# A change to a kernel

A Trainium2 kernel in raw Bass. Each change is traced through the code before it is run; then its result is given, and at the end why.

## The inputs

From the reference program:

~~~python
D_MODEL = 2048
BATCH = 1
SEQ = 256
DEPTH = 1
DEC_BATCH = 8
DEC_SEQ = 4
PAST_LEN = 2048
PAGE_SIZE = 128
MIX_WIDTH = D_MODEL
GLA_WIDTH = MIX_WIDTH // 2
GLA_HEADS = 4
GLA_DV = GLA_WIDTH // GLA_HEADS
GLA_DK = GLA_DV // 2
GLA_GATE_RANK = 16
GLA_TAU = 16.0
GLA_CHUNK = 16
MOBA_WIDTH = MIX_WIDTH - GLA_WIDTH
MOBA_HEADS = 8
MOBA_DH = MOBA_WIDTH // MOBA_HEADS
MOBA_BLOCK = 256
MOBA_TOPK = 3
MOBA_QBLOCK = 16
PEER_HEADS = 8
PEER_NKEYS = 128
PEER_EXPERTS = PEER_NKEYS * PEER_NKEYS
PEER_TOPK = 16
PEER_QDIM = 128
PEER_TOKEN_BLOCK = 128
PLE_DIM = 256
RMS_EPS = 1e-6
IN_WIDTHS = (GLA_HEADS * GLA_DK, GLA_HEADS * GLA_DK, GLA_WIDTH, GLA_WIDTH, GLA_GATE_RANK,
             MOBA_WIDTH, MOBA_WIDTH, MOBA_WIDTH)
IN_TOTAL = sum(IN_WIDTHS)
kernel_name = 'hymba_gla_moba_peer_decode_step'
_drawn_inputs = setup_inputs
def setup_inputs(seed: int = 0) -> dict:
    key = jax.random.key(seed)
    ks = jax.random.split(key, 24)
    n_pages = PAST_LEN // PAGE_SIZE
    n_used = DEC_BATCH * n_pages
    n_phys = n_used + (n_used + 3) // 4
    D = D_MODEL
    gla_k = GLA_HEADS * GLA_DK
    def nrm(k, shape, s=1.0):
        return s * jax.random.normal(k, shape, jnp.float32)
    return {
        'x_prompt': nrm(ks[0], (BATCH, SEQ, D)),
        'x_sample': nrm(ks[1], (DEC_BATCH, DEC_SEQ, D)),
        'cache_k': nrm(ks[2], (DEPTH, n_phys, PAGE_SIZE, MOBA_HEADS, MOBA_DH)),
        'cache_v': nrm(ks[3], (DEPTH, n_phys, PAGE_SIZE, MOBA_HEADS, MOBA_DH)),
        'state_gla': nrm(ks[4], (DEPTH, DEC_BATCH, GLA_HEADS, GLA_DK, GLA_DV)),
        'page_table': jax.random.permutation(ks[5], n_phys)[:n_used].reshape(DEC_BATCH, n_pages).astype(jnp.int32),
        'p_prompt': nrm(ks[6], (DEPTH, BATCH, SEQ, PLE_DIM)),
        'p_sample': nrm(ks[7], (DEPTH, DEC_BATCH, DEC_SEQ, PLE_DIM)),
        'g_mix': 1.0 + nrm(ks[8], (DEPTH, D), 0.1),
        'w_in': nrm(ks[9], (DEPTH, D, IN_TOTAL), D ** -0.5),
        'w_gate_up': nrm(ks[10], (DEPTH, GLA_GATE_RANK, gla_k), GLA_GATE_RANK ** -0.5),
        'b_gate': nrm(ks[11], (DEPTH, gla_k), 0.1),
        'g_gla_out': 1.0 + nrm(ks[12], (DEPTH, GLA_DV), 0.1),
        'w_out': nrm(ks[13], (DEPTH, MIX_WIDTH, D), MIX_WIDTH ** -0.5),
        'g_ffn': 1.0 + nrm(ks[14], (DEPTH, D), 0.1),
        'w_peer_q': nrm(ks[15], (DEPTH, D, PEER_HEADS * PEER_QDIM), D ** -0.5),
        'peer_sub_keys': nrm(ks[16], (DEPTH, PEER_HEADS, 2, PEER_NKEYS, PEER_QDIM // 2), (PEER_QDIM // 2) ** -0.5),
        'peer_u': nrm(ks[17], (DEPTH, PEER_EXPERTS, D), D ** -0.5),
        'peer_v': nrm(ks[18], (DEPTH, PEER_EXPERTS, D), PEER_HEADS ** -0.5),
        'w_ple_gate': nrm(ks[19], (DEPTH, D, D), D ** -0.5),
        'w_ple_proj': nrm(ks[20], (DEPTH, PLE_DIM, D), PLE_DIM ** -0.5),
        'g_final': 1.0 + nrm(ks[21], (D,), 0.1),
    }
def setup_inputs(seed=0):
    import zlib
    import numpy as np
    out = dict(_drawn_inputs(seed))
    spreads = {}
    factors = {}
    for name, (base, spread) in spreads.items():
        noise = np.random.default_rng([zlib.crc32(name.encode()), seed]).standard_normal(out[name].shape)
        drawn = base * np.exp(spread * noise) if base else spread * noise
        out[name] = __import__('jax').numpy.asarray(drawn.astype(out[name].dtype))
    for name, factor in factors.items():
        out[name] = (out[name] * factor).astype(out[name].dtype)
    return out
~~~

## The kernel

This version passes the check below. Parts that the changes do not touch are left out, as marked.

~~~python
from contextlib import ExitStack
import numpy as np
import concourse.bass as bass
from concourse import mybir
F32 = mybir.dt.float32
I32 = mybir.dt.int32
U32 = mybir.dt.uint32
ALU = mybir.AluOpType
ACT = mybir.ActivationFunctionType
AX = mybir.AxisListType
P = 128
D = 2048
KT = D // P
T = 256
DB, TQ = 8, 4
TS = DB * TQ
N = T + TS
# ... lines 18 to 20 left out
GH, GDK, GDV = 4, 128, 256
MH, DH = 8, 128
RANK = 16
PH, PK, PKEYS = 8, 16, 128
NEXP = PKEYS * PKEYS
HK = PH * PK
# ... lines 27 to 29 left out
LOW = -3e38
SCALE = float(DH) ** -0.5
QG, KG, RG, VG, VM, QM, KM = 0, 4, 8, 16, 24, 32, 40
OT = VG
NIN = 48
NMO = 24
GT3 = (NIN - NMO) // DB
NOUT, NPQ, NPLE = 16, 8, 16
SLOTS = 4
WT = KT * P
# ... lines 40 to 46 stand in the diff
NCONST = 12
class Link:
    def __init__(self, eng, sem):
        self.eng, self.sem, self.n, self.turn, self.per = eng, sem, 0, None, 0
    def count(self):
        return self.n if self.turn is None else self.turn * self.per + self.n
    def __call__(self, ins):
        self.n += 1
        ins.then_inc(self.sem, 1)
        self.eng.wait_ge(self.sem, self.count())
    def enter(self, turn, per):
        self.turn, self.per, self.first = turn, per, self.n
    def leave(self, turns):
        assert self.n - self.first == self.per, (self.n - self.first, self.per)
        self.n = self.first + turns * self.per
        self.turn = None
def program(nc, A, O):
    ctx = ExitStack()
    with ctx:
        def sb(name, shape, dt=F32):
            return ctx.enter_context(nc.sbuf_tensor(name, shape, dt))
        def sem(name):
            return ctx.enter_context(nc.semaphore(name))
        xT = sb("xT", [P, KT, N])
        aT = sb("aT", [P, KT, N])
        wring = sb("wring", [P, SLOTS, WS])
        big = sb("big", [P, 28160])
        ident = sb("ident", [P, P])
        ones = sb("ones", [P, P])
        masks = sb("masks", [P, len(LEVELS), P])
        subk = sb("subk", [P, PH, PKEYS])
# ... lines 78 to 96 left out
        flata = aT[:, :, :].rearrange("p k n -> p (k n)")
# ... lines 98 to 101 left out
        st = states[:, :, :].rearrange("p s c -> p (s c)")
        gatt, gatt_s, gatt_top = st[:, 0:1024], st[0:TS, 1024:1152], st[:, 1152:1664]
        gtmp, gtmp_s = st[:, 1664:2688], st[0:TS, 2688:2816]
        gsp = flata[:, 0:GH * GDV]
        pdist = flata[:, 2304:2688]
        pbias = [flata[:, 2688 + i * 384:3072 + i * 384] for i in range(2)]
        pprob = [flata[:, 3456 + i * 384:3840 + i * 384] for i in range(2)]
        kflat = big[:, NIN * N + 3 * D:NIN * N + 3 * D + 8 * 1024]
# ... lines 110 to 118 left out
        rows = late[:, 2880:3072]
        rowpair = [rows[:, i * TS:(i + 1) * TS] for i in range(2)]
        rowof = [rows[:, (2 + i) * TS:(3 + i) * TS] for i in range(4)]
        torows = late[0:TS, 3072:3072 + 3 * P]
        alike = st[:, 720:720 + P]
        qpad = st[:, 0:MH * 36]
# ... lines 125 to 132 stand in the diff
        o += 3 * P
        hid = big[:, o:o + 3 * P]
        o += 3 * P
        eidx = big[:, o:o + 3 * P].bitcast(U32)
        o += 3 * P
        coef = big[:, o:o + 3 * P]
        o += 3 * P
# ... lines 140 to 158 stand in the diff
        r0 = o
        two = big[:, r0:r0 + 2 * P].rearrange("p (s k) -> p s k", k=P)
        r0 += 2 * P
        half = big[:, r0:r0 + 32].rearrange("p (s k) -> p s k", k=16)
        r0 += 32
        halfi = big[:, r0:r0 + 32].bitcast(U32).rearrange("p (s k) -> p s k", k=16)
        r0 += 32
        halff = big[:, r0:r0 + 32].rearrange("p (s k) -> p s k", k=16)
        r0 += 32
        cand = big[:, r0:r0 + 256]
        r0 += 256
        onehot = big[:, r0:r0 + 512].rearrange("p (s k i) -> p s k i", k=16, i=16)
        r0 += 512
        top1 = big[:, r0:r0 + 16]
        r0 += 16
        pos1 = big[:, r0:r0 + 16].bitcast(U32)
        r0 += 16
        posi = big[:, r0:r0 + 32].bitcast(U32).rearrange("p (s k) -> p s k", k=16)
        r0 += 32
        posf = big[:, r0:r0 + 32].rearrange("p (s k) -> p s k", k=16)
        r0 += 32
        exf = big[:, r0:r0 + 48].rearrange("p (s k) -> p s k", k=16)
        r0 += 48
        iota16 = big[:, r0:r0 + 16]
# ... lines 183 to 191 stand in the diff
        sub_ = subk[:, :, :].rearrange("p h k -> p (h k)")
        gate = [sub_[:, i * T:(i + 1) * T] for i in range(2)]
# ... lines 194 to 200 stand in the diff
        wz = wring[:, 0, WT:WT + KT * RANK].rearrange("p (k r) -> p k r", r=RANK)
        zT = st[0:RANK, 0:N]
        wgu = st[0:RANK, 512:1024]
        ps = ctx.enter_context(nc.psum_tensor("ps", [P, 8, 512], F32))
        epsc = small[:, 20:21]
        def sems(text):
            return [sem(n) for n in text.split()]
        subk_in = sem("subk_in")
        const_in, x_again, late_in, ple_in = sems("const_in x_again late_in ple_in")
        x_in = [sem(f"x_in{q}") for q in range(4)]
        sums_done, attn_in, gproj_free, gbank_free = sems("sums_done attn_in gproj_free gbank_free")
        gproj_in = [sem(f"gproj_in{j}") for j in range(GT3)]
        w_in = [sem(f"w_in{k}") for k in range(SLOTS)]
        w_slots_free = sem("w_slots_free")
        banks_free = sem("banks_free")
        ones_set, eps_set = sems("ones_set eps_set")
        squares, sum_sq, roots, normed, y_ready = sems("squares sum_sq roots normed y_ready")
        sq_added, emb_mm, emb_out = sems("sq_added emb_mm emb_out")
        z_done, z_out, gate_mm, gate_out, loga_ln = sems("z_done z_out gate_mm gate_out loga_ln")
        vt_done, vt_out = sems("vt_done vt_out")
        exps_in, exps_out = sems("exps_in exps_out")
        lev_in, lev_mm, lev_out = sems("lev_in lev_mm lev_out")
        kend_in, kexp_out, kend_t, kend_out = sems("kend_in kexp_out kend_t kend_out")
        og_mm, og_out, gs_mm, gs_out = sems("og_mm og_out gs_mm gs_out")
        state_in = [sem(f"state_in{i}") for i in range(2)]
        state_out, states_gone, vb_done, state_mm, state_new = sems("state_out states_gone vb_done state_mm state_new")
        og_sq, og_ssum, og_rt, silu_done, og_done = sems("og_sq og_ssum og_rt silu_done og_done")
        pb_done, pq_mm, pq_s, pe_done, pp_done, pt_mm, pt_out, po_mm, po_out = sems(
            "pb_done pq_mm pq_s pe_done pp_done pt_mm pt_out po_mm po_out")
        k_in = [sem(f"k_in{i}") for i in range(2)]
        v_in = [sem(f"v_in{i}") for i in range(4)]
        k_free, v_free = sems("k_free v_free")
        qp_done, qk_done, sc_out, sx_done, rden_done, pT_mm, pT_out, pv_done, so_out, sot_mm, sot_out = sems(
# ... lines 234 to 246 stand in the diff
        dve_own, act_own, stored, kv_stored, waits_over = sems("dve_own act_own stored kv_stored waits_over")
        HS_OUT, HST_MM, HST_OUT, GATES_MM, GATES_OUT, HS_NEW, HS_SQ, SS_MM, SS_OUT, YS_READY = range(1, 11)
        block = ctx.enter_context(nc.Block())
        TT = [(0, P), (P, P), (T, TS)]
        NG = NPG // 4
        W_OUT, W_PQ = NMO // SLOTS, (NMO + NOUT) // SLOTS
        n_pages = A["kT"].shape[0]
        tile_of = lambda j: min(j // P, 2)
        turns = NU // UNITS
        heads = 2 * PH
        tops = [0, 1]
        for i in range(1, heads):
            tops += [i + 1] * (i + 1 < heads) + [heads + i - 1] * (i <= PH)
        exps = []
        for i in range(heads):
            exps += [i] + [heads + i - 2] * (2 <= i <= PH + 1)
# ... lines 263 to 265 left out
        def _(sp):
            consts = ((ident[:, :], A["ident"]), (masks[:, :, :], A["masks"]),
# ... lines 268 to 271 left out
            for dst, src in consts:
                sp.dma_start(dst, src).then_inc(const_in, 16)
            def weights(turn, width, src, first):
                for k in range(SLOTS):
                    sp.wait_ge(w_slots_free, (turn + first) * SLOTS + k + 1)
                    sp.dma_start(wring[:, k, 0:width], src[bass.ds(turn * SLOTS + k, 1), :, :]
                                 .rearrange("a p w -> p (a w)")).then_inc(w_in[k], 16)
            def k_pages(b, *groups):
                for g in groups:
                    sp.wait_ge(k_free, b * NG + g + 1)
                    for pg in range(4):
                        page = sp.value_load(pages[0:1, bass.ds(b * NPG + g * 4 + pg, 1)], min_val=0, max_val=n_pages - 1)
                        sp.dma_start(kring[:, (g % 2) * 4 + pg, :, :].rearrange("p h k -> p (h k)"),
                                     A["kT"][bass.ds(page, 1), :, :].rearrange("a p c -> p (a c)")).then_inc(k_in[g % 2], 16)
            def v_pages(b, *pairs):
                for g in pairs:
                    sp.wait_ge(v_free, b * 2 * NG + g + 1)
                    for pg in range(2):
                        page = sp.value_load(pages[0:1, bass.ds(b * NPG + g * 2 + pg, 1)], min_val=0, max_val=n_pages - 1)
                        sp.dma_start(vring[(g % 4) * 2 + pg],
                                     A["v"][bass.ds(page, 1), :, :].rearrange("a p c -> p (a c)")).then_inc(v_in[g % 4], 16)
# ... lines 293 to 296 left out
            with sp.Fori(0, NMO // SLOTS) as i:
                for k in range(SLOTS):
                    sp.wait_ge(w_slots_free, i * SLOTS + k + 1)
                    sp.dma_start(wring[:, k, 0:WT], A["w_in"][bass.ds(i * SLOTS + k + NIN - NMO, 1), :, :]
                                 .rearrange("a p w -> p (a w)")).then_inc(w_in[k], 16)
# ... lines 302 to 304 left out
            for dst, src in ((sbias, "sbias"), (sown, "sown"), (rows, "rows"), (torows, "torows"), (alike, "alike")):
                sp.dma_start(dst, A[src]).then_inc(attn_in, 16)
            for j in range(GT3):
                sp.wait_ge(w_slots_free, NMO + j + 1)
                gla_weights(0, j)
            sp.wait_ge(w_slots_free, NMO + SLOTS)
            k_pages(0, 2, 3)
            sp.wait_ge(vt_out, 6)
            for t, (lo, n) in enumerate(TT):
                sp.dma_start(O["v_new"][lo:lo + n, :], vnat[0:n, t, 1024:2048]).then_inc(kv_stored, 16)
# ... lines 315 to 337 left out
            with sp.Fori(0, DB - 2) as b:
# ... lines 339 to 341 left out
            sp.wait_ge(gproj_free, NIN - NMO + GT3)
            sp.dma_start(pdist, A["pdist"]).then_inc(late_in, 16)
            sp.wait_ge(v_free, DB * 2 * NG + 4)
            sp.dma_start(subk[:, :, :], A["subk"]).then_inc(subk_in, 16)
            weights(0, WT, A["w_out"], W_OUT)
            sp.wait_ge(gs_out, 1)
            sp.dma_start(O["s_prompt"], gsp).then_inc(kv_stored, 16)
            sp.wait_ge(kv_stored, 16 * 5)
            sp.wait_ge(og_done, 8)
# ... lines 351 to 358 stand in the diff
                sp.dma_start(pnat[k], A["w_pp"][:, k, :]).then_inc(ple_in, 16)
            sp.dma_start(gfins, A["g_fins"]).then_inc(ple_in, 16)
            sp.dma_start(alike2, A["alike"]).then_inc(ple_in, 16)
            for j in range(NPLE):
                if j == 1:
                    sp.wait_ge(emb_mm, NPLE + 1)
                if 3 <= j < 3 + UR:
                    sp.wait_ge(u_read, NU - UR + (j - 3) + 1)
                if j == 3 + UR:
                    sp.wait_ge(u_read, NU)
                if j > 3 + UR:
                    sp.wait_ge(pe_units, NU - VR + (j - 4 - UR) + 1)
                sp.dma_start(wple[j], A["w_ple"][j, :, :]).then_inc(wple_in[j][0], 16)
# ... lines 372 to 378 left out
        def _(pool):
            pool.memset(ones[:, :], 1.0).then_inc(ones_set, 1)
            def state_load(b, par):
                pool.dma_start(gstate[par], A["s0"][bass.ds(b, 1), :, :].rearrange("a p c -> p (a c)")).then_inc(state_in[par], 16)
# ... lines 383 to 397 left out
            pool.memset(small[:, 21:22], 0.0).then_inc(states_gone, 1)
            def gather_u(j):
# ... lines 400 to 403 left out
                if j >= UR:
                    pool.wait_ge(u_read, j - UR + 1)
                then_plain(pool)
                pool.indirect_dma_start(uring[j % UR], None, A["u"],
                                        bass.IndirectOffsetOnAxis(ap=eidx[:, j:j + 1], axis=0)).then_inc(u_in[j % UR], 16)
            def gather_v(j):
                before = j - VR
                if before >= 0:
                    pool.wait_ge(pe_units, before + 1)
                then_plain(pool)
                pool.indirect_dma_start(vring2[j % VR], None, A["vt"],
# ... lines 415 to 423 stand in the diff
        @block.scalar
        def _(act):
            own = Link(act, act_own)
            for q in range(4):
                act.dma_start(xT[:, 4 * q:4 * q + 4, :], A["xT"][:, 4 * q:4 * q + 4, :]).then_inc(x_in[q], 16)
            def root(n):
                act.wait_ge(sum_sq, n)
                act.activation(rstd[:, :], ps[:, 7, 0:N], ACT.Sqrt, bias=epsc, scale=1.0 / D).then_inc(roots, 1)
            def copy_out(i, first, dst):
                for k in range(SLOTS):
                    act.wait_ge(w_slots_free, (i + first) * SLOTS + k + 1 + SLOTS)
                    act.activation(dst[:, bass.ds(i * SLOTS + k, 1), :].rearrange("p a n -> p (a n)"), ps[:, k, 0:N],
                                   ACT.Copy).then_inc(banks_free, 1)
            def values_out(q0):
                for t, (lo, n) in enumerate(TT):
                    for q in range(2):
                        m = 6 * (q0 == 0) + 2 * t + q
                        act.wait_ge(vt_done, m + 1)
                        act.activation(vnat[0:n, t, (q0 + q) * 512:(q0 + q + 1) * 512], ps[0:n, m % 4, :], ACT.Copy).then_inc(vt_out, 1)
# ... lines 443 to 448 left out
            act.activation(zT, ps[0:RANK, 6, 0:N], ACT.Copy).then_inc(z_out, 1)
# ... lines 450 to 461 left out
            def gla_out(b, j):
                act.wait_ge(gproj_free, b * GT3 + j + 1 + GT3)
                act.activation(proj[:, bass.ds(b * GT3 + j, 1), :].rearrange("p a n -> p (a n)"), ps[:, 3, 0:N], ACT.Copy).then_inc(gbank_free, 1)
            with act.Fori(0, DB) as b:
# ... lines 466 to 471 left out
                act.activation(sprobT, ps[:, 4, :], ACT.Copy).then_inc(pT_out, 1)
                act.activation(sownT, ps[0:TS, 5, 0:TS], ACT.Copy).then_inc(pT_out, 1)
# ... lines 474 to 476 left out
                act.activation(so[:, 0:512], ps[:, 6, :], ACT.Copy, scale=small[:, 18:19]).then_inc(so_out, 1)
                act.activation(so[:, 512:1024], ps[:, 7, :], ACT.Copy, scale=small[:, 18:19]).then_inc(so_out, 1)
# ... lines 479 to 491 left out
            def prompt_exps(h):
# ... lines 493 to 495 left out
                act.activation(pbias[s], pdist, ACT.Copy, scale=2.0 ** (-8.0 * (h + 1) / MH)).then_inc(pb_done, 1)
# ... lines 497 to 500 left out
            def prompt_copies(h):
                act.wait_ge(pt_mm, h + 1)
                act.activation(pprobT[h % 2], ps[:, 7, 0:384], ACT.Copy).then_inc(pt_out, 1)
                act.wait_ge(po_mm, h + 1)
                act.activation(proj[:, OT + 8 + h, 0:T], ps[:, 7, 0:T], ACT.Copy).then_inc(po_out, 1)
            act.wait_ge(late_in, 16)
            for m in range(len(LEVELS) + 1):
                decays(m)
                if m == 0:
                    for t, (lo, n) in enumerate(TT):
                        act.wait_ge(kend_t, t + 1)
                        act.activation(kend[0:n, t, :], ps[0:n, 4 + t, :], ACT.Copy).then_inc(kend_out, 1)
# ... lines 513 to 518 left out
                act.activation(osq[:, 2 * h:2 * h + 2, :], proj[:, OT + 2 * h:OT + 2 * h + 2, :], ACT.Square).then_inc(og_sq, 1)
            for h in range(GH):
                act.wait_ge(og_ssum, h + 1)
                act.activation(ek[:, h, :], ps[:, 6 + h % 2, 0:N], ACT.Sqrt, bias=epsc, scale=1.0 / GDV).then_inc(og_rt, 1)
            act.wait_ge(gs_mm, 1)
# ... lines 524 to 538 stand in the diff
            def exponentials(head):
                c = slice(head * PK, (head + 1) * PK)
                act.wait_ge(top_done, tops.index(head) + 1)
                act.activation(weight[:, c], topv[:, c], ACT.Exp, bias=negm[:, head:head + 1],
                               accum_out=rsum[:, head:head + 1]).then_inc(exp_done, 1)
            def gelu(turn_):
# ... lines 545 to 550 stand in the diff
                    if j >= 4:
                        act.wait_ge(pe_units, j - 3)
                    token, n = (ident, P) if j < 2 * P else (fold, TS)
                    act.activation(diag[:, j % 4, 0:n], token[:, :], ACT.Copy, scale=coef[:, j:j + 1]).then_inc(diag_set, 1)
            def natural_out(t):
                act.wait_ge(pe_units, (t + 1) * P)
                for c in range(4):
                    act.activation(ynat[t][:, c * 512:(c + 1) * 512], ps[:, 4 * t + c, :], ACT.Copy).then_inc(yn_out, 1)
            def embedding_out(a, b):
                for j in range(a, b):
                    act.wait_ge(emb_mm, j + 1)
                    act.wait_ge(yt_mm, 1 if j < 8 else 2)
                    act.activation(emb[:, j, :], ps[:, 1 + j % 3, 0:T], ACT.Copy).then_inc(emb_out, 1)
            def square(j):
                act.wait_ge(el_done, j + 1)
                if j >= 2:
                    act.wait_ge(sq_summed, j - 1)
                act.activation(sqr[j % 2], emb[:, j, :], ACT.Square).then_inc(sqr_done, 1)
            for turn_ in range(turns - 2):
                if turn_ >= 2:
# ... lines 571 to 581 stand in the diff
            embedding_out(0, 8)
            diagonals(2 * P + 8, 2 * P + 10)
            embedding_out(8, NPLE)
            act.wait_ge(emb_mm, NPLE + 1)
            act.activation(embs, ps[:, 1 + NPLE % 3, :], ACT.Copy).then_inc(emb_out, 1)
            diagonals(2 * P + 10, 2 * P + 12)
            gelu(turns - 2)
            done = 2 * P + 12
            for j in range(NPLE):
                if j == 4:
                    gelu(turns - 1)
# ... lines 593 to 598 left out
                diagonals(done, min(done + V_AFTER[j], NU))
                done += V_AFTER[j]
                if j == 11:
                    act.wait_ge(pe_units, NU)
                    act.wait_ge(u_read, NU)
                    act.activation(hs, ps[:, 0, :], ACT.Copy).then_inc(sample_step, 1)
                if j == 13:
                    act.wait_ge(sample_step, HST_MM)
                    act.activation(hsT, ps[:, 1, :], ACT.Copy).then_inc(sample_step, 1)
            square(NPLE - 1)
            act.wait_ge(ssq_mm, 1)
            act.activation(rstd[:, 0:T], ps[:, 3, 0:T], ACT.Sqrt, bias=epsc, scale=1.0 / D).then_inc(roots, 1)
# ... lines 611 to 615 left out
            act.activation(ssum, ps[:, 1, 0:1], ACT.Sqrt, bias=epsc, scale=1.0 / D).then_inc(sample_step, 1)
        @block.tensor
        def _(pe):
# ... lines 619 to 624 left out
            def tiles(i, first, rhs, normed_first=None):
                for k in range(SLOTS):
                    pe.wait_ge(w_in[k], (i + first + 1) * 16)
                    pe.wait_ge(banks_free, (i + first) * SLOTS + k + 1)
                    for kt in range(KT):
                        if k == 0 and normed_first is not None:
                            pe.wait_ge(normed, normed_first + kt + 1)
                        mm = pe.matmul(ps[:, k, 0:N], wring[:, k, kt * P:(kt + 1) * P], rhs[:, kt, :],
                                       start=(kt == 0), stop=(kt == KT - 1))
                    mm.then_inc(w_slots_free, 1)
            pe.wait_ge(ones_set, 1)
            for kt in range(KT):
                if kt % 4 == 0:
                    pe.wait_ge(squares, kt // 4 + 1)
# ... lines 639 to 641 left out
            for kt in range(KT):
                pe.wait_ge(normed, kt + 1)
# ... lines 644 to 660 left out
            pe.wait_ge(banks_free, SLOTS + NMO)
# ... lines 662 to 694 left out
            def turn(b):
# ... lines 696 to 699 left out
                pe.transpose(ps[0:TS, 5, 0:TS], sownp, ident[0:TS, 0:TS]).then_inc(pT_mm, 1)
# ... lines 701 to 711 left out
            def values(b, early):
                pe.wait_ge(pT_out, 2 * b + 2)
                for g in range(2 * NG):
# ... lines 715 to 719 left out
                    for c in range(2):
                        for pg in range(2):
                            j = 2 * (g % 2) + pg
                            mm = pe.matmul(ps[j * TS:(j + 1) * TS, 6 + c, :], sprobT[:, (g // 2) * P + j * TS:(g // 2) * P + (j + 1) * TS],
                                           vring[2 * (g % 4) + pg][:, c * 512:(c + 1) * 512], start=(g < 2), stop=(g >= 2 * NG - 2 and j > 0),
                                           tile_position=(0, j * TS))
# ... lines 726 to 770 left out
            pe.wait_ge(gbank_free, 1 + NIN - NMO)
# ... lines 772 to 834 left out
            for j in range(8):
# ... lines 836 to 839 left out
                v0, v1, v2 = (vnat[0:n, t, h * GDV + c * P:h * GDV + (c + 1) * P] for t, (_, n) in enumerate(TT))
# ... lines 841 to 855 left out
                    mm = pe.matmul(ps[:, 6 + h % 2, 0:N], ones[:, :], osq[:, 2 * h + c, :], start=(c == 0), stop=(c == 1))
                mm.then_inc(og_ssum, 1)
            pe.wait_ge(gs_out, 1)
            pe.wait_ge(og_done, 8)
# ... lines 860 to 891 stand in the diff
                    if j >= 3:
                        pe.wait_ge(emb_out, j - 2)
                    for kt in range(2):
                        mm = pe.matmul(ps[:, 1 + j % 3, 0:T], pnat[kt][:, j * P:(j + 1) * P], pleT[:, kt, 0:T], start=(kt == 0), stop=(kt == 1))
                    mm.then_inc(emb_mm, 1)
            def sample_embedding():
                pe.wait_ge(emb_out, NPLE - 2)
                for kt in range(2):
                    for c in range(4):
                        mm = pe.matmul(ps[c * TS:(c + 1) * TS, 1 + NPLE % 3, :], pleT[:, kt, T:N], pnat[kt][:, c * 512:(c + 1) * 512],
                                       start=(kt == 0), stop=(kt == 1), tile_position=(0, c * TS), skip_group_check=True)
                mm.then_inc(emb_mm, 1)
            def back(t):
                pe.wait_ge(yn_out, 4 * t + 4)
                for kt in range(KT):
                    mm = pe.transpose(ps[:, 4 * t + kt // 4, (kt % 4) * P:(kt % 4 + 1) * P], ynat[t][:, kt * P:(kt + 1) * P], ident[:, :])
# ... lines 908 to 931 left out
            def gate_tile(j):
                pe.wait_ge(*wple_in[j])
# ... lines 934 to 976 left out
        def _(dve):
            own = Link(dve, dve_own)
            dve.memset(epsc, EPS).then_inc(eps_set, 1)
            def normalise(n, src, dst, gain, then):
                dve.wait_ge(roots, n)
# ... lines 982 to 997 left out
            for lo in (0, P):
                for h in range(GH):
                    ins = dve.tensor_tensor_scan(cumb[:, h, lo:lo + P], ones[:, :], dist_e[:, h, lo:lo + P],
# ... lines 1001 to 1006 left out
            dve.wait_ge(banks_free, SLOTS + NMO)
# ... lines 1008 to 1063 left out
            for h in range(GH):
                dve.tensor_scalar(kendT[:, h, 0:T], cumb[:, h, 0:T], -1.0, cumb[:, h, T - 1:T], ALU.mult, ALU.add)
                b_ = cumb[:, h, T:N].rearrange("p (b x) -> p b x", x=TQ)
                ins = dve.tensor_tensor(kendT[:, h, T:N].rearrange("p (b x) -> p b x", x=TQ), b_[:, :, TQ - 1:TQ].broadcast_to([P, DB, TQ]), b_, ALU.subtract)
            ins.then_inc(kend_in, 1)
            dve.wait_ge(gbank_free, 1 + NIN - NMO)
            dve.tensor_scalar(proj[:, QG:QG + 4, :], proj[:, QG:QG + 4, :], float(GDK) ** -0.5, None, ALU.mult).then_inc(lev_in, 1)
            dve.wait_ge(lev_in, 1)
            def distances(m):
                B = 2 << m
                n = N if m < 2 else T
                blocks = lambda a: a.rearrange("p (c x) -> p c x", x=B)
                for h in range(GH):
                    src = blocks(cumb[:, h, 0:n])
                    ins = dve.tensor_tensor(blocks(dist_e[:, h, 0:n]), src, src[:, :, B // 2 - 1:B // 2].broadcast_to([P, n // B, B]), ALU.subtract)
                ins.then_inc(exps_in, 1)
# ... lines 1080 to 1085 left out
            def add_level(m):
# ... lines 1087 to 1095 left out
                for c, n, w, to, tmp in parts:
                    mk = mask[0:n, 0:w].rearrange("p (o t) -> p o t", o=1).broadcast_to([n, GH, w])
                    ins = dve.tensor_tensor(v(tmp if m else to, w), v(ps[0:n, c, 0:GH * w], w), mk, ALU.mult)
                own(ins)
                if m:
                    for c, n, w, to, tmp in parts:
                        ins = dve.tensor_tensor(to, to, tmp, ALU.add)
# ... lines 1103 to 1106 left out
            def request_state(b):
                dve.wait_ge(state_mm, b + 1)
                dve.tensor_copy(proj[:, OT:OT + 8, T + b * TQ:T + (b + 1) * TQ], ps[:, 3, 0:8 * TQ].rearrange("p (j t) -> p j t", t=TQ))
                for h in range(GH):
                    s_ = gstate[b % 2][:, h * GDV:(h + 1) * GDV]
                    ins = dve.scalar_tensor_tensor(out=s_, in0=s_, scalar=ebend[:, h, b:b + 1],
                                                   in1=ps[:, 4 + h // 2, (h % 2) * GDV:(h % 2 + 1) * GDV], op0=ALU.mult, op1=ALU.add)
                ins.then_inc(state_new, 1)
# ... lines 1115 to 1156 left out
            own(dve.reciprocal(ek, ek))
            for j in range(8):
                ins = dve.scalar_tensor_tensor(out=proj[:, OT + j, :], in0=proj[:, OT + j, :], scalar=ggla[:, j % 2:j % 2 + 1],
                                               in1=ek[:, j // 2, :], op0=ALU.mult, op1=ALU.mult)
            own(ins)
# ... lines 1162 to 1167 stand in the diff
                own.enter(i, 2 * SLOTS)
                for k in range(SLOTS):
                    dve.wait_ge(w_slots_free, (i + W_OUT) * SLOTS + k + 1 + SLOTS)
                    x_ = xT[:, bass.ds(i * SLOTS + k, 1), :].rearrange("p a n -> p (a n)")
                    dve.tensor_tensor(x_, x_, ps[:, k, 0:N], ALU.add).then_inc(banks_free, 1)
                    dve.wait_ge(banks_free, (i + W_OUT) * SLOTS + k + 1 + SLOTS)
                    add_square(x_)
# ... lines 1175 to 1183 stand in the diff
                    for l, x in enumerate(lists):
                        ins = dve.max(values[l][:, at], x)
                    own(ins)
                    then_plain(dve)
                    for l, x in enumerate(lists):
                        ins = dve.max_index(index[l][:, at], values[l][:, at], x)
                    own(ins)
                    then_plain(dve)
                    if r == 0:
                        for l, x in enumerate(lists):
                            ins = dve.match_replace(x, values[l][:, at], x, LOW)
# ... lines 1195 to 1203 stand in the diff
                own(dve.tensor_tensor(cand.rearrange("p (i j) -> p i j", j=16),
                                      half[:, 0, :].rearrange("p (i o) -> p i o", o=1).broadcast_to([P, 16, 16]),
                                      half[:, 1, :].rearrange("p (o j) -> p o j", o=1).broadcast_to([P, 16, 16]), ALU.add))
                then_plain(dve)
# ... lines 1208 to 1210 left out
                dve.tensor_scalar(negm[:, head:head + 1], top1[:, 0:1], -1.0, None, ALU.mult)
                own(dve.tensor_scalar(posi[:, 1], pos1, 15, None, ALU.bitwise_and))
                own(dve.tensor_copy(posf, posi))
                for s in range(2):
                    ins = dve.tensor_tensor(onehot[:, s], iota16.rearrange("p (o i) -> p o i", o=1).broadcast_to([P, 16, 16]),
                                            posf[:, s].rearrange("p (k o) -> p k o", o=1).broadcast_to([P, 16, 16]), ALU.is_equal)
                own(ins)
                for s in range(2):
                    ins = dve.tensor_tensor(onehot[:, s], onehot[:, s], halff[:, s].rearrange("p (o i) -> p o i", o=1).broadcast_to([P, 16, 16]), ALU.mult)
                own(ins)
                own(dve.tensor_reduce(exf[:, 0:2], onehot, AX.X, ALU.add))
                own(dve.scalar_tensor_tensor(out=exf[:, 2], in0=exf[:, 0], scalar=float(PKEYS), in1=exf[:, 1], op0=ALU.mult, op1=ALU.add))
                dve.tensor_copy(eidx[:, column:column + PK], exf[:, 2]).then_inc(top_done, 1)
            def weights_of(head):
                c = slice(head * PK, (head + 1) * PK)
                dve.wait_ge(exp_done, exps.index(head) + 1)
                own(dve.reciprocal(rsum[:, head:head + 1], rsum[:, head:head + 1]))
                own(dve.tensor_scalar(weight[:, c], weight[:, c], rsum[:, head:head + 1], None, ALU.mult))
            def coefficients(turn_):
                c = slice(turn_ * UNITS, (turn_ + 1) * UNITS)
                dve.wait_ge(gelu_done, turn_ + 1)
                dve.tensor_tensor(coef[:, c], weight[:, c], ghid[:, c], ALU.mult).then_inc(coef_done, 1)
            def dots(a, b):
                for j in range(a, b):
                    dve.wait_ge(u_in[j % UR], (j // UR + 1) * 16)
                    if j:
                        dve.wait_ge(u_read, j)
                    dve.tensor_tensor_reduce(prod, uring[j % UR], cnat[:, tile_of(j), :], 1.0, 0.0, ALU.mult, ALU.add,
                                             hid[:, j:j + 1]).then_inc(u_read, 1)
            def quarters(x):
                for g in range(1, 4):
                    part = slice(TS * g, TS * g + TS)
                    ins = dve.tensor_copy(x[part, 2 * P:2 * P + TS], x[part, 2 * P + TS * g:2 * P + TS * g + TS])
                return ins
            def add_back(t):
                lo, n = TT[t]
                dve.wait_ge(yt_mm, t + 1)
                for q in range(4):
# ... lines 1249 to 1276 stand in the diff
                if i == PH + 1:
                    dve.wait_ge(top_done, len(tops) - (heads - 2 - i))
                    quarters(eidx).then_inc(late_idx, 1)
                    own(quarters(weight))
# ... lines 1281 to 1315 left out
            dve.wait_ge(roots, 3)
# ... lines 1317 to 1327 left out
            dve.scalar_tensor_tensor(out=hs, in0=hs, scalar=ssum, in1=gfins, op0=ALU.mult, op1=ALU.mult).then_inc(sample_step, 1)
# ... lines 1329 to 1341 left out
    row = np.arange(P)[:, None]
# ... lines 1343 to 1346 left out
    own = [np.where((tok // TQ == b) & (tok % TQ <= row_q), row_slope * (tok % TQ - row_q), NEG) for b in range(DB)]
# ... lines 1348 to 1360 left out
def kernel(**inputs):
# ... lines 1362 to 1364 left out
    w_in = x["w_in"][0]
# ... lines 1366 to 1373 left out
        "w_in": _weight_tiles(np.concatenate([col(0), col(1), col(3), col(2), col(7), col(5), col(6)], 1)),
# ... lines 1375 to 1382 left out
        "w_pq": _weight_tiles(x["w_peer_q"][0]),
# ... lines 1384 to 1399 left out
    A = {k[3:]: nc.dram_tensor(k, v.shape, mybir.dt.from_np(v.dtype), kind="ExternalInput").ap() for k, v in arrays.items()}
# ... lines 1401 to 1411 left out
~~~

## The check

Each version is built for the chip and then run in the instruction-level simulator with its race detector on. The run must end, and the outputs must be finite and agree with the reference within bounds. A version can fail by a data race, a semaphore race, a deadlock, NaN or inf, wrong values, a read of memory that it has not written, or a refusal by the build. The simulator fills memory that was never written with NaN and refuses most reads of bytes that still belong to an earlier tile. The race detector takes semaphore waits and drains, with what follows from them, as order. Queue order serves between TensorE's matmuls and transposes, except in the row-tile case below; on another engine it does not order a compute instruction's write after an earlier compute instruction's read, whatever the distance. It also counts as data races, when nothing orders them, two engines on one PSUM bank and 32-partition quadrant, reads included; two matmuls from different row tiles of one tiling mode into one bank and quadrant; and two Pool instructions in which different Q7 cores both read or both write the same 16 partitions, the cores being counted from each operand's start partition. A wait on an engine's compute instruction covers its earlier compute instructions. Most reads of SBUF or PSUM bytes last written under another tensor's name are refused, padding included.

## Change 1, to the kernel above

~~~diff
--- before.py
+++ after.py
@@ -40,7 +40,7 @@
 WS = WT + KT * RANK
 UNITS = 8
 NU = 2 * P + TS
-LAG = 16
+LAG = 24
 UR, VR = 7, 5
 V_AFTER = (1, 2, 1, 2, 1, 3, 3, 3, 3, 2, 2, 0, 0, 0, 0, 0)
 LEVELS = (1, 2, 3, 4, 5, 6, 7)
@@ -125,8 +125,8 @@
         s8 = st[0:TS, 512:704]
         psum8 = st[:, 704:712]
         cnat = big[:, 0:3 * D].rearrange("p (t c) -> p t c", c=D)
-        slot = [big[:, (3 + k) * D:(4 + k) * D] for k in range(8)]
-        o = 11 * D
+        slot = [big[:, 2 * D + PH * N + k * D:2 * D + PH * N + (k + 1) * D] for k in range(8)]
+        o = 10 * D + PH * N
         prod = big[:, o:o + D]
         o += D
         weight = big[:, o:o + 3 * P]
@@ -140,19 +140,13 @@
         ghid = big[:, o:o + 3 * P]
         o += 3 * P
         assert o <= 28160
-        r0 = 8 * D
-        qpT = big[:, r0:r0 + PH * N].rearrange("p (h n) -> p h n", n=N)
-        r0 += PH * N
-        qrep = big[:, r0:r0 + PH * P].rearrange("p (h g n) -> p h g n", g=4, n=TS)
-        r0 += PH * P
-        crep = big[:, r0:r0 + KT * P].rearrange("p (k g n) -> p k g n", g=4, n=TS)
-        assert r0 + KT * P <= 11 * D
+        qpT = big[:, 2 * D:2 * D + PH * N].rearrange("p (h n) -> p h n", n=N)
         wflat = wring[:, :, :].rearrange("p s w -> p (s w)")
-        score01 = wflat[:, 0:32 * P].rearrange("p (s a k) -> p s a k", s=2, k=P)
-        score2 = st[:, 0:16 * P].rearrange("p (s a k) -> p s a k", s=2, k=P)
-        diag = wflat[:, 4 * D:4 * D + 4 * P].rearrange("p (s c) -> p s c", c=P)
-        uring = slot[0:5] + [wflat[:, (2 + k) * D:(3 + k) * D] for k in range(2)]
-        vring2 = slot[5:8] + [flata[:, k * D:(k + 1) * D] for k in range(2)]
+        scores01 = wflat[:, 2 * WS:2 * WS + 32 * P].rearrange("p (a t s k) -> p a t s k", t=2, s=2, k=P)
+        scores2 = st[:, 0:16 * P].rearrange("p (a s k) -> p a s k", s=2, k=P)
+        diag = wflat[:, 2 * WS + 32 * P:2 * WS + 36 * P].rearrange("p (s c) -> p s c", c=P)
+        uring = slot[0:7]
+        vring2 = [slot[7]] + [wflat[:, k * D:(k + 1) * D] for k in range(2)] + [flata[:, k * D:(k + 1) * D] for k in range(2)]
         topv = st[:, 2560:2560 + 3 * P]
         negm, rsum = st[:, 2048:2048 + 3 * PH], st[:, 2048 + 3 * PH:2048 + 6 * PH]
         ynat = [cnat[:, 0, :], cnat[:, 1, :]]
@@ -183,9 +177,11 @@
         assert r0 + 16 <= 28160
         sq1 = proj[:, 0:KT, :]
         sqt = st[:, 0:N]
+        assert 2 * D + 512 <= 2 * WS
         pleT = masks[:, :, :].rearrange("p m t -> p (m t)")[:, 0:PLE // P * N].rearrange("p (k n) -> p k n", n=N)
-        pnat = [wflat[:, 0:D], st[:, 0:D]]
-        wple = ([wflat[:, D:2 * D], wflat[:, 0:D], st[:, 0:D]] + [uring[(NU - UR + i) % UR] for i in range(UR)] +
+        late0, late1 = (wflat[:, 2 * WS + k * D:2 * WS + (k + 1) * D] for k in range(2))
+        pnat = [late1, st[:, 0:D]]
+        wple = ([late0, late1, st[:, 0:D]] + [uring[(NU - UR + i) % UR] for i in range(UR)] +
                 [cnat[:, 2, :]] + [vring2[(NU - VR + i) % VR] for i in range(VR)])
         assert len(wple) == KT
         emb = big[:, 0:KT * T].rearrange("p (j n) -> p j n", n=T)
@@ -194,7 +190,7 @@
         sqr = [sub_[:, (2 + i) * T:(3 + i) * T] for i in range(2)]
         sqa = rstd[:, 0:T]
         alike2 = masks[:, :, :].rearrange("p m t -> p (m t)")[:, 2 * N:2 * N + P]
-        gfins = wflat[:, 4 * D + 512:4 * D + 1024]
+        gfins = wflat[:, 2 * D:2 * D + 512]
         embs = flata[:, 2 * D:2 * D + 512]
         hs, hsT, gates, junk = (prod[:, i * 512:(i + 1) * 512] for i in range(4))
         ssum = small[:, 24:25]
@@ -234,13 +230,13 @@
             "qp_done qk_done sc_out sx_done rden_done pT_mm pT_out pv_done so_out sot_mm sot_out")
         psum_in, bsum_mm, sel_in, sel_mm, max_in, max_mm, top_in, top_mm, den_mm = sems(
             "psum_in bsum_mm sel_in sel_mm max_in max_mm top_in top_mm den_mm")
-        rep_done, score_mm, score_out, cn_mm, cn_out = sems("rep_done score_mm score_out cn_mm cn_out")
+        query_mm, query_out, score_mm, score_out, cn_mm, cn_out = sems("query_mm query_out score_mm score_out cn_mm cn_out")
         u_in = [sem(f"u_in{k}") for k in range(UR)]
         vt_in = [sem(f"vt_in{k}") for k in range(VR)]
         top_done, exp_done, late_idx, u_read, gelu_done, coef_done = sems("top_done exp_done late_idx u_read gelu_done coef_done")
         diag_set, pe_units, yn_out, yt_mm, yt_out = sems("diag_set pe_units yn_out yt_mm yt_out")
         sig_done, gate_done, el_done, sqr_done, ssq_mm, tile_mm = sems("sig_done gate_done el_done sqr_done ssq_mm tile_mm")
-        wple_in = ([(sem(f"wple_in{k}"), 16) for k in range(5)] + [(w_in[k], (NMO + NOUT + NPQ) // SLOTS * 16 + 16) for k in range(SLOTS)] +
+        wple_in = ([(sem(f"wple_in{k}"), 16) for k in range(5)] + [(w_in[k], (NMO + NOUT) // SLOTS * 16 + (64 if k < 2 else 0) + 16) for k in range(SLOTS)] +
                    [(gproj_in[k], DB * 16 + 16) for k in range(GT3)] + [(x_in[k], 32) for k in range(4)])
         sq_summed = sem("sq_summed")
         sample_step = sem("sample_step")
@@ -351,8 +347,12 @@
             sp.dma_start(xT[:, :, :], A["xT"]).then_inc(x_again, 16)
             with sp.Fori(1, NOUT // SLOTS) as i:
                 weights(i, WT, A["w_out"], W_OUT)
-            with sp.Fori(0, NPQ // SLOTS) as i:
-                weights(i, WT, A["w_pq"], W_PQ)
+            for h in range(NPQ):
+                if h < 2:
+                    sp.wait_ge(w_slots_free, NMO + NOUT + h + 1)
+                else:
+                    sp.wait_ge(query_mm, h - 1)
+                sp.dma_start(wring[:, h % 2, 0:WT], A["w_pq"][h, :, :]).then_inc(w_in[h % 2], 16)
             sp.dma_start(pleT, A["pleT"]).then_inc(ple_in, 16)
             sp.wait_ge(top_done, tops.index(heads - 1) + 1)
             for k in range(2):
@@ -415,9 +415,11 @@
                                         bass.IndirectOffsetOnAxis(ap=eidx[:, j:j + 1], axis=0)).then_inc(vt_in[j % VR], 16)
             for j in range(LAG):
                 gather_u(j)
-            pool.wait_ge(score_mm, 12)
-            pool.wait_ge(cn_mm, 12)
             for j in range(NU):
+                if j == 1:
+                    pool.wait_ge(query_mm, NPQ)
+                if j == 3:
+                    pool.wait_ge(cn_mm, 12)
                 if j + LAG < NU:
                     gather_u(j + LAG)
                 gather_v(j)
@@ -524,15 +526,13 @@
             own(act.activation(gsp[:, 0:512], ps[:, 2, :], ACT.Copy))
             act.activation(gsp[:, 512:1024], ps[:, 3, :], ACT.Copy).then_inc(gs_out, 1)
             root(2)
-            with act.Fori(0, NPQ // SLOTS) as i:
-                copy_out(i, W_PQ, qpT)
-            for t in range(3):
-                if t == 2:
-                    act.wait_ge(states_gone, 1)
-                for q in range(4):
-                    act.wait_ge(score_mm, 4 * t + q + 1)
-                    to, a0 = (score2, 4 * (q % 2)) if t == 2 else (score01, PH * t + 4 * (q % 2))
-                    act.activation(to[:, q // 2, a0:a0 + 4, :].rearrange("p a k -> p (a k)"), ps[:, q, :], ACT.Copy).then_inc(score_out, 1)
+            def query_copied(h):
+                act.wait_ge(query_mm, h + 1)
+                act.activation(qpT[:, h, :], ps[:, h % 2, 0:N], ACT.Copy).then_inc(query_out, 1)
+            def scores_copied(h):
+                act.wait_ge(score_mm, h + 1)
+                act.activation(scores01[:, h].rearrange("p t s k -> p (t s k)"), ps[:, 2 + h % 2, :], ACT.Copy).then_inc(score_out, 1)
+            def turned(t):
                 for q in range(4):
                     act.wait_ge(cn_mm, 4 * t + q + 1)
                     act.activation(cnat[:, t, q * 512:(q + 1) * 512], ps[:, 4 + q, :], ACT.Copy).then_inc(cn_out, 1)
@@ -545,6 +545,24 @@
                 c = slice(turn_ * UNITS, (turn_ + 1) * UNITS)
                 act.wait_ge(u_read, (turn_ + 1) * UNITS)
                 act.activation(ghid[:, c], hid[:, c], ACT.Gelu).then_inc(gelu_done, 1)
+            query_copied(0)
+            scores_copied(0)
+            turned(0)
+            for h in range(1, NPQ):
+                query_copied(h)
+                if h >= 2:
+                    scores_copied(h - 1)
+                if h == 3:
+                    exponentials(0)
+                if h == 6:
+                    gelu(0)
+            scores_copied(NPQ - 1)
+            turned(1)
+            act.wait_ge(states_gone, 1)
+            for q in range(4):
+                act.wait_ge(score_mm, PH + q + 1)
+                act.activation(scores2[:, 2 * q:2 * q + 2].rearrange("p a s k -> p (a s k)"), ps[:, q, :], ACT.Copy).then_inc(score_out, 1)
+            turned(2)
             def diagonals(a, b):
                 for j in range(a, b):
                     act.wait_ge(coef_done, j // UNITS + 1)
@@ -571,11 +589,12 @@
                     diagonals((turn_ - 2) * UNITS, (turn_ - 1) * UNITS)
                     if turn_ - 2 == P // UNITS:
                         natural_out(0)
-                if turn_ % 2 == 0 and turn_ < 2 * heads:
+                if turn_ % 2 == 0 and 0 < turn_ < 2 * heads:
                     exponentials(turn_ // 2)
                 if turn_ % 2 and 2 <= turn_ // 2 <= PH + 1:
                     exponentials(heads + turn_ // 2 - 2)
-                gelu(turn_)
+                if turn_:
+                    gelu(turn_)
             diagonals(2 * P, 2 * P + 4)
             natural_out(1)
             diagonals(2 * P + 4, 2 * P + 8)
@@ -860,32 +879,62 @@
             with pe.Fori(0, NOUT // SLOTS) as i:
                 tiles(i, W_OUT, proj[:, OT:OT + KT, :])
             sum_squares(1)
-            with pe.Fori(0, NPQ // SLOTS) as i:
-                tiles(i, W_PQ, aT, normed_first=KT)
-            pe.wait_ge(banks_free, SLOTS + NMO + NOUT + NPQ)
-            pe.wait_ge(roots, 2)
-            pe.wait_ge(subk_in, 16)
-            for t, (lo, n) in enumerate(TT):
-                if t == 2:
-                    pe.wait_ge(rep_done, 8)
+            def query_tile(h):
+                pe.wait_ge(w_in[h % 2], (NMO + NOUT) // SLOTS * 16 + (h // 2 + 1) * 16)
+                if h >= 2:
+                    pe.wait_ge(query_out, h - 1)
+                for kt in range(KT):
+                    if h == 0:
+                        pe.wait_ge(normed, KT + kt + 1)
+                    mm = pe.matmul(ps[:, h % 2, 0:N], wring[:, h % 2, kt * P:(kt + 1) * P], aT[:, kt, :], start=(kt == 0), stop=(kt == KT - 1))
+                mm.then_inc(query_mm, 1)
+            def head_scores(h):
+                pe.wait_ge(query_out, h + 1)
+                if h >= 2:
+                    pe.wait_ge(score_out, h - 1)
+                for t in range(2):
+                    for hf in range(2):
+                        rows = slice(64 * hf, 64 * hf + 64)
+                        mm = pe.matmul(ps[:, 2 + h % 2, (2 * t + hf) * P:(2 * t + hf + 1) * P], qpT[rows, h, t * P:(t + 1) * P],
+                                       subk[rows, h, :], start=True, stop=True)
+                mm.then_inc(score_mm, 1)
+            def sample_scores():
+                pe.wait_ge(score_out, PH)
                 for q in range(4):
-                    if t:
-                        pe.wait_ge(score_out, 4 * (t - 1) + q + 1)
                     for f in range(4):
-                        h, hf = 4 * (q % 2) + f, q // 2
+                        h, hf = 2 * q + f // 2, f % 2
                         rows = slice(64 * hf, 64 * hf + 64)
-                        lhs = qpT[rows, h, lo:lo + n] if t < 2 else qrep[rows, h, :, :].rearrange("p g n -> p (g n)")
-                        mm = pe.matmul(ps[:, q, f * P:(f + 1) * P], lhs, subk[rows, h, :], start=True, stop=True)
+                        for c in range(4):
+                            mm = pe.matmul(ps[c * TS:(c + 1) * TS, q, f * P:(f + 1) * P], qpT[rows, h, T:N], subk[rows, h, :],
+                                           start=True, stop=True, tile_position=(64 * hf, c * TS), skip_group_check=True)
                     mm.then_inc(score_mm, 1)
+            def turn_normed(t):
+                lo, n = TT[t]
                 for q in range(4):
                     if t:
                         pe.wait_ge(cn_out, 4 * (t - 1) + q + 1)
                     for f in range(4):
                         kt = 4 * q + f
-                        src = aT[:, kt, lo:lo + n] if t < 2 else crep[:, kt, :, :].rearrange("p g n -> p (g n)")
-                        mm = pe.transpose(ps[:, 4 + q, f * P:(f + 1) * P], src, ident[:, :])
+                        if t < 2:
+                            mm = pe.transpose(ps[:, 4 + q, f * P:(f + 1) * P], aT[:, kt, lo:lo + n], ident[:, :])
+                        else:
+                            for c in range(4):
+                                mm = pe.matmul(ps[c * TS:(c + 1) * TS, 4 + q, f * P:(f + 1) * P], aT[:, kt, T:N], ident[:, :],
+                                               start=True, stop=True, tile_position=(0, c * TS), skip_group_check=True)
                     mm.then_inc(cn_mm, 1)
-            pe.wait_ge(score_out, 12)
+            pe.wait_ge(subk_in, 16)
+            query_tile(0)
+            head_scores(0)
+            turn_normed(0)
+            for h in range(1, NPQ):
+                query_tile(h)
+                if h >= 2:
+                    head_scores(h - 1)
+            head_scores(NPQ - 1)
+            turn_normed(1)
+            sample_scores()
+            turn_normed(2)
+            pe.wait_ge(score_out, PH + 4)
             pe.wait_ge(cn_out, 12)
             def embedding(a, b):
                 for j in range(a, b):
@@ -1162,6 +1211,9 @@
             dve.wait_ge(silu_done, 1)
             for j in range(8):
                 dve.tensor_tensor(proj[:, OT + j, :], proj[:, OT + j, :], proj[:, RG + j, :], ALU.mult).then_inc(og_done, 1)
+            for j in range(16):
+                ins = dve.memset(iota16[:, j:j + 1], float(j))
+            own(ins)
             dve.wait_ge(x_again, 16)
             own(dve.memset(rstd[:, :], 0.0))
             with dve.Fori(0, NOUT // SLOTS) as i:
@@ -1175,9 +1227,6 @@
                 own.leave(NOUT // SLOTS)
             dve.sem_inc(sq_added, 1)
             normalise(2, xT, aT, gffn, normed)
-            for j in range(16):
-                ins = dve.memset(iota16[:, j:j + 1], float(j))
-            own(ins)
             def top16(lists, values, index):
                 for r in range(2):
                     at = slice(8 * r, 8 * r + 8)
@@ -1195,9 +1244,9 @@
                         own(ins)
                         then_plain(dve)
             def top_head(head):
-                scores, a = (score01, head) if head < heads else (score2, head - heads)
+                scores = scores01[:, head % PH, head // PH] if head < heads else scores2[:, head - heads]
                 column = head * PK
-                own(dve.tensor_copy(two, scores[:, :, a, :]))
+                own(dve.tensor_copy(two, scores))
                 then_plain(dve)
                 top16([two[:, s] for s in range(2)], [half[:, s] for s in range(2)], [halfi[:, s] for s in range(2)])
                 dve.tensor_copy(halff, halfi)
@@ -1249,28 +1298,23 @@
                     x_ = xT[:, 4 * q:4 * q + 4, lo:lo + n]
                     ins = dve.tensor_tensor(x_, x_, ps[:, 4 * (t % 2) + q, :].rearrange("p (k n) -> p k n", n=P)[:, :, 0:n], ALU.add)
                 ins.then_inc(yt_out, 1)
-            dve.wait_ge(score_out, 3)
+            dve.wait_ge(score_out, 1)
             top_head(0)
-            dve.wait_ge(normed, 2 * KT)
-            dve.wait_ge(banks_free, SLOTS + NMO + NOUT + NPQ)
-            dve.wait_ge(states_gone, 1)
-            for g in range(4):
-                dve.tensor_copy(qrep[:, :, g, :], qpT[:, :, T:N]).then_inc(rep_done, 1)
-                dve.tensor_copy(crep[:, :, g, :], aT[:, :, T:N]).then_inc(rep_done, 1)
             dve.wait_ge(cn_out, 4)
             for i in range(heads):
                 j0 = i * PK
                 dots(j0, j0 + 4)
                 if i:
                     coefficients(2 * i - 1)
-                if i == 1:
-                    dve.wait_ge(score_out, 12)
+                if i + 1 < PH:
+                    dve.wait_ge(score_out, i + 2)
                 if i + 1 < heads:
                     top_head(i + 1)
                 weights_of(i)
                 dots(j0 + 4, j0 + 12)
                 coefficients(2 * i)
                 if 1 <= i <= PH:
+                    dve.wait_ge(score_out, PH + 4)
                     top_head(heads + i - 1)
                 if 2 <= i <= PH + 1:
                     weights_of(heads + i - 2)
~~~

### Trace

1. The diff, hunk by hunk.
- `LAG` goes from 16 to 24.
- `slot`, `o`: rings start at 2D+PH·N = 6400; `prod` starts at 22784.
- `qpT` moves to `big` 4096..6400; `qrep` and `crep` go. `scores01` (wflat 4608..8704), `scores2` (st), `diag` (8704..9216), `uring` (slots 0-6) and `vring2` (slot 7, two in wflat, two in flata) are re-laid.
- `late0`, `late1`, `pnat`, `wple` and `gfins` move in wflat.
- `query_mm` and `query_out` replace `rep_done`; the `wple_in` counts for `w_in` change.
- SP: `w_pq` is streamed through wring slots 0 and 1.
- Pool: the waits move to j==1 and j==3.
- ACT: per-head copies, with `exponentials(0)` and `gelu(0)` hoisted.
- PE: `query_tile` (banks 0, 1), `head_scores` (banks 2, 3), `sample_scores` (banks 0-3), `turn_normed` (banks 4-7).
- DVE: the iota memset is earlier, the replication is gone, and the score waits change.

2. Space. `o` = 22784, +2048 for `prod`, +5·384 gives 26752. The scratch adds 256+32·3+256+512+16+16+32+32+48+16 = 1280, giving 28032 ≤ 28160. In wflat, `diag` ends at 4608+4608 = 9216 = 4·2304. Both fit.

3. `qpT` at 4096..6400 overlaps `proj` rows 16-22, which the w_out matmuls read, and `cnat[:,2,:]` (4096..6144). Is the first write early? `query_copied(0)` waits `query_mm` 1, and that PE increment follows the w_out tiles. The write to `cnat[:,2,:]` by `turned(2)` waits `cn_mm` 9, issued after `sample_scores()`, the last reader of `qpT`. Closed by PE completion order.

4. `w_pq` in wring. For h=0 the wait is `w_slots_free` ≥ NMO+NOUT+1 = 41 and for h=1 it is 42, which are slots 0 and 1 of the last w_out trip. For h=2, `query_mm` 1 frees slot 0; for h=7, `query_mm` 6 frees slot 1. PE waits `w_in[h%2]` at 160+(h//2+1)·16: 176 for h=0 and 224 for h=6. That adds 64 per slot for k<2, matching `wple_in`. One DMA at a time is in flight per slot semaphore. Counts agree.

5. V rings in wflat. `gather_v(1)` writes 0..2048 and `gather_v(2)` 2048..4096; both follow `pool.wait_ge(query_mm, NPQ)`. `gather_v(3)` writes flata, after `cn_mm` 12, hence after the last read of aT. Every earlier reader is covered.

6. `head_scores` in PSUM. The lines are `rows = slice(64 * hf, 64 * hf + 64)` and output `ps[:, 2 + h % 2, (2 * t + hf) * P:...]`. For h=0, t=0, hf=0: K=64 from partitions 0..63, row tile 0, writing bank 2, columns 0..127, all four quadrants. For hf=1: partitions 64..127, row tile 64, writing bank 2, columns 128..255, the same four quadrants. Both are 64-row by 128-column tiles of one mode. Is there a wait between them? The only waits, `query_out` ≥ 1 and from h=2 `score_out`, stand before the loops; the one increment comes after all four matmuls.

7. Does TensorE queue order serve? The Trainium skill's PSUM page states that different row tiles cannot access the same PSUM bank at the same time, that the ISA does not prevent it, and that software must synchronise them; it reports error 1004 for such pairs at four or more fp32 columns per matmul. Here there are 128 columns. Disjoint columns do not help, since the hazard is per bank and quadrant. The check likewise excludes row tiles from queue order.

8. Did the removed code have the same pairing? There `h, hf = 4 * (q % 2) + f, q // 2`, with bank `q`: banks 0 and 1 took only hf=0 and banks 2 and 3 only hf=1. Each bank kept one row tile, and reuse across t went through `score_out`. The new packing drops that separation. The suspicion in step 6 stands: an unordered pair on the first head.

9. `sample_scores` has it again: `hf = f % 2`, `tile_position=(64 * hf, c * TS)`, bank q. For q=0, c=0, f=0 and f=1 use row tiles 0 and 64 in bank 0, quadrant 0, with no wait between.

10. `turn_normed(2)` uses `tile_position=(0, c * TS)` with K=128: one row tile, four column quadrants. No conflict. Its replica matmuls against `ident` write fp32 into banks 4-7 after `cn_out`.

11. ACT against PE on banks. ACT reads bank 2+h%2 after `score_mm` h+1, and PE rewrites it at h+2 after `score_out` h+1. Query banks are held likewise by `query_out`. `sample_scores` waits `score_out` 8, which on ACT follows all query copies. These handshakes are sound.

12. LAG. Can Pool, DVE and ACT block each other? Pool at j=3 first runs `gather_u(27)`, which waits `u_read` ≥ 27-7+1 = 21, that is dot 20; only then comes `gather_v(3)`. On DVE at i=1, `dots(16, 20)` ends at `u_read` 20, and `weights_of(1)` must pass before `dots(20, 28)`. It waits for `exponentials(1)`, which ACT issues at turn 2 after `diagonals(0, 8)`. Diagonal 7 waits `pe_units` ≥ 4, that is unit 3.

13. Unit 3 consumes `vring2[3]`, filled by `gather_v(3)`. The PE wait for it is in left-out lines, though `gather_v`'s own `pe_units` wait counts one per unit. Thus gather_v(3) → unit 3 → diagonal 7 → exponentials(1) → dot 20 → gather_u(27) → gather_v(3) is a cycle. With `LAG` = 16 Pool at j=3 wanted only `u_read` 13. The change appears to carry a hang as well, later in the run.

14. The early iota memset writes `big` 28016..28032, inside `kflat`. `og_done` work follows the attention phases, but the full list of earlier readers there is in left-out lines; nothing printed shows a conflict.

15. Ranking. The row-tile pair in bank 2 arises at `head_scores(0)`, on every schedule, before any dot product. The cycle of steps 12 and 13 is reached only in the second head's units. The forecast is that the race detector reports unordered matmuls from two row tiles in one PSUM bank and quadrant first, with a hang behind it.

Verdict before the run: it fails with a data race (chance of passing: 3 in 100).

### Result

The version failed with a data race.

~~~text
PsumBankConflict: PSUM bank conflict (core 0): PE WRITE(ps) and the earlier PE WRITE(ps) both use PSUM bank 2, partitions 0-31, and nothing orders them: the earlier instruction is PE instruction #2978 and engine PE is only synchronized with PE instructions through #2977. PSUM collision: two Tensor Engine matmuls from different row tiles (stationary operands at SBUF partitions 0 and 64, tiling mode 64x128) write the same PSUM bank quadrant (partitions 0-127 and 0-127) without ordering. The PE array runs different row tiles of one tiling mode concurrently; on trn2 this is NRT error 1004 (PSUM_COLLISION) at 4 or more fp32 columns per matmul and silently wrong sums at 1-2 columns.
Prior Instruction I-8271 :  PE Matmult wait:S[query_out]>=1 out=[dt.float32@ps_set+1024:[[4096, 128], [1, 128]]] in=[dt.float32@subk_set:[[1024, 64], [1, 128]], dt.float32@big_set+4096:[[28160, 64], [1, 128]]] start_tensor_calc=True stop_tensor_calc=True tile_size=(64, 128) tile_position=(0, 0) 
Current Instruction I-8272 :  PE Matmult out=[dt.float32@ps_set+1152:[[4096, 128], [1, 128]]] in=[dt.float32@subk_set+65536:[[1024, 64], [1, 128]], dt.float32@big_set+1806336:[[28160, 64], [1, 128]]] start_tensor_calc=True stop_tensor_calc=True tile_size=(64, 128) tile_position=(64, 0) 
~~~

## Trying a fix

Step 6 names the reported pair: #2977 and #2978 are `head_scores(0)` at `t` 0, `hf` 0 and 1, writing bank 2 from `tile_position` (0, 0) and (64, 0). Step 9's pair and the cycle of steps 12 and 13, from `LAG = 24`, need mending too.

~~~diff
--- before.py
+++ after.py
@@ -41,5 +41,5 @@
 UNITS = 8
 NU = 2 * P + TS
-LAG = 24
+LAG = 16
 UR, VR = 7, 5
 V_AFTER = (1, 2, 1, 2, 1, 3, 3, 3, 3, 2, 2, 0, 0, 0, 0, 0)
@@ -532,5 +532,6 @@
             def scores_copied(h):
                 act.wait_ge(score_mm, h + 1)
-                act.activation(scores01[:, h].rearrange("p t s k -> p (t s k)"), ps[:, 2 + h % 2, :], ACT.Copy).then_inc(score_out, 1)
+                act.activation(scores01[:, h, :, 0, :], ps[:, 2, 0:2 * P].rearrange("p (t k) -> p t k", k=P), ACT.Copy)
+                act.activation(scores01[:, h, :, 1, :], ps[:, 3, 0:2 * P].rearrange("p (t k) -> p t k", k=P), ACT.Copy).then_inc(score_out, 1)
             def turned(t):
                 for q in range(4):
@@ -562,5 +563,6 @@
             for q in range(4):
                 act.wait_ge(score_mm, PH + q + 1)
-                act.activation(scores2[:, 2 * q:2 * q + 2].rearrange("p a s k -> p (a s k)"), ps[:, q, :], ACT.Copy).then_inc(score_out, 1)
+                a0 = 4 * (q % 2)
+                act.activation(scores2[:, a0:a0 + 4, q // 2, :], ps[:, q, :].rearrange("p (a k) -> p a k", k=P), ACT.Copy).then_inc(score_out, 1)
             turned(2)
             def diagonals(a, b):
@@ -891,10 +893,10 @@
             def head_scores(h):
                 pe.wait_ge(query_out, h + 1)
-                if h >= 2:
-                    pe.wait_ge(score_out, h - 1)
+                if h:
+                    pe.wait_ge(score_out, h)
                 for t in range(2):
                     for hf in range(2):
                         rows = slice(64 * hf, 64 * hf + 64)
-                        mm = pe.matmul(ps[:, 2 + h % 2, (2 * t + hf) * P:(2 * t + hf + 1) * P], qpT[rows, h, t * P:(t + 1) * P],
+                        mm = pe.matmul(ps[:, 2 + hf, t * P:(t + 1) * P], qpT[rows, h, t * P:(t + 1) * P],
                                        subk[rows, h, :], start=True, stop=True)
                 mm.then_inc(score_mm, 1)
@@ -903,5 +905,5 @@
                 for q in range(4):
                     for f in range(4):
-                        h, hf = 2 * q + f // 2, f % 2
+                        h, hf = 4 * (q % 2) + f, q // 2
                         rows = slice(64 * hf, 64 * hf + 64)
                         for c in range(4):
~~~

Each score bank now takes one row tile between ACT handshakes, and the copies restore the layout that `top_head` reads. `head_scores(h)` must wait for `score_out` h, because both banks serve every head; ACT issues that copy before `query_copied(h + 1)`, so no cycle arises. With `LAG` 16, `gather_v(3)` needs `u_read` 13, below the 20 available. The remaining risk is a hidden fault in the new memory layout, whose earlier readers partly stand in left-out lines. Chance of passing: 77 in 100.

The patched version passed the check.

The run confirms the patched version under the check; it was not run on a chip. One row tile per score bank, with the handshakes, cures the fault. Given up: bank alternation between heads and the deeper `LAG`. The cycle rests partly on a left-out PE wait, and neither `LAG = 16` nor the `sample_scores` hunk was tested alone. "#2977 and #2978" is misread: the message calls #2978 "the earlier instruction" and #2977 the last one synchronised.

## Why change 1 failed

The deciding rule is the one on the Trainium skill's PSUM page: matmuls from different row tiles of one tiling mode must not write one bank and quadrant unordered, and queue order does not serve there. Before the change, `hf = q // 2` gave each bank a single row tile, and its reuse for the next t waited on `score_out`.

A chip would be harmed: 128 columns per matmul is in the range where that page reports error 1004.

The trace in hindsight. The forecast before the first run was right. Steps 6 to 8 decided it, and they hold.

The result settles step 6. It does not settle the pair of step 9 or the hang of steps 12 and 13, which no run reached. The printed lines show the pair of step 9, and they support the hang at `LAG` = 24. The patched version lacks that cycle: with `LAG` = 16, `gather_u(19)` wants `u_read` 13, and the dots before `weights_of(1)` already raise it to 20.

Step 13 rested on an unprinted PE wait for the V rows, as it said; step 14 rested on left-out readers.

To carry over. When a change repacks row-tiled matmuls (K of 64 or less) in PSUM, list the stationary operand's start partition for every matmul into each bank and quadrant: two row tiles of one tiling mode there need a wait or an explicit drain between them, or separate banks or quadrants, even at disjoint columns.
